# A change to a kernel

A Trainium2 kernel in raw Bass. Each change is traced through the code before it is run; then its result is given, and at the end why.

## The inputs

From the reference program:

~~~python
D_MODEL = 1024
BATCH = 1
SEQ = 512
DEPTH = 1
CHUNK = 64
EPS = 1e-6
ATT_HEADS = 16
ATT_KV_HEADS = 2
HEAD_DIM = 64
ATT_GROUP = ATT_HEADS // ATT_KV_HEADS
ATT_WIDTH = ATT_HEADS * HEAD_DIM
KV_WIDTH = ATT_KV_HEADS * HEAD_DIM
WINDOW = 128
WINDOW_CHUNKS = WINDOW // CHUNK
KEY_BLOCK = (WINDOW_CHUNKS + 1) * CHUNK
ROPE_DIM = HEAD_DIM // 4
ROPE_THETA = 500000.0
SG_BLOCK = 128
SG_GROUPS = 8
SG_WIDTH = 1024
SG_GROUP_WIDTH = SG_WIDTH // SG_GROUPS
N_BRANCHES = 2
IN_SIZES = [ATT_WIDTH, KV_WIDTH, KV_WIDTH, ATT_WIDTH,
            SG_WIDTH, SG_WIDTH, SG_WIDTH,
            N_BRANCHES * D_MODEL]
IN_WIDTH = int(sum(IN_SIZES))
IN_SPLITS = [int(s) for s in np.cumsum(IN_SIZES)[:-1]]
N_META = 16
D_MIX = D_MODEL
D_POOL = D_MIX // 4
POOL_WINDOWS = (2, 4, 8, 16)
POOL_GROUPS = len(POOL_WINDOWS)
POOL_GW = D_POOL // POOL_GROUPS
D_CONV = D_MIX // 4
CONV_K = 31
D_RNN = D_MIX - D_POOL - D_CONV
RG_HEADS = 8
RG_HD = D_RNN // RG_HEADS
RG_CONV_K = 4
RG_C = 8.0
def setup_inputs(seed=0):
    out = dict(first_inputs(seed))
    for name, value in second_inputs(seed + 1).items():
        if name != "x":
            out[name + "_2"] = value
    return out
def setup_inputs(seed=0):
    import zlib
    import numpy as np
    out = dict(_drawn_inputs(seed))
    spreads = {}
    factors = {'b_merge': 23.925,
     'att_sinks': 48.332,
     'sg_ln_g': 8.0,
     'sg_ln_b': 40.453,
     'convb_dw_b_2': 5.869,
     'convb_ln_g_2': 3.67,
     'convb_ln_b_2': 8.0,
     'rg_b_a_2': 62.499,
     'rg_b_x_2': 42.084,
     'sg_b': 3.02}
    for name, (base, spread) in spreads.items():
        noise = np.random.default_rng([zlib.crc32(name.encode()), seed]).standard_normal(out[name].shape)
        drawn = base * np.exp(spread * noise) if base else spread * noise
        out[name] = __import__('jax').numpy.asarray(drawn.astype(out[name].dtype))
    for name, factor in factors.items():
        out[name] = (out[name] * factor).astype(out[name].dtype)
    return out
~~~

## The kernel

This version passes the check below. Parts that the changes do not touch are left out, as marked.

~~~python
import concourse.bass as bass
from concourse import mybir
from contextlib import ExitStack
F32 = mybir.dt.float32
R32 = mybir.dt.float32r
ALU = mybir.AluOpType
ACT = mybir.ActivationFunctionType
AX = mybir.AxisListType
D = 1024
S = 512
NM = 16
SM = S + NM
# ... lines 13 to 21 left out
    def done(self, name, key=None, by=1):
        kind = self.kind(name)
        if kind not in self.sems:
            self.sems[kind] = self.new_sem("s_" + kind)
        self.count[kind] = self.count.get(kind, 0) + by
        self.value[name, key] = self.count[kind]
        return self.sems[kind], by
class Waits:
    def __init__(self, engine, book):
        self.engine, self.book, self.passed = engine, book, {}
    def wait_ge(self, name, key=None):
        kind = self.book.kind(name)
        value = self.book.value[name, key] if key is not None else self.book.count[kind]
        if self.passed.get(kind, 0) < value:
            self.passed[kind] = value
            self.engine.wait_ge(self.book.sems[kind], value)
# ... lines 38 to 44 left out
    def wait_ge(self, name, key=None):
        pass
def weight_blocks():
    blocks, tiles = [], []
    def cols(nm, r0, c0, n, kk=8, per=2):
        for c in range(n):
            tiles.extend((len(blocks), i) for i in range(per))
            blocks.append((nm, r0, c0 + 1024 // kk * per * c, kk, per))
# ... lines 53 to 88 left out
P11, P_7, P_5, P12, P_6, P_3, P_4 = range(7)
def build(nc, t):
    with ExitStack() as ctx:
# ... lines 92 to 101 left out
        P = sb("P", [128, 2048])
# ... lines 103 to 215 left out
        OT, Z = (F.rearrange("p (t c) -> p t c", t=4) for F in (F1f, X[:].rearrange("p k n -> p (k n)")))
        Hl_flat = Hl[:].rearrange("p k n -> p (k n)")
        by4 = lambda ap: ap.rearrange("p (k n) -> p k n", k=4)
        by2 = lambda ap: ap.rearrange("p (k n) -> p k n", k=2)
        x_parts = [tuple(by4(a[:, c:c + 1024]) for c in (o, o + 1024))
                   for a, o in ((Hl_flat, 0), (Hl_flat, 2048), (x_part, 0))]
        x_sum = by4(tmpf[:, 2048:3072])
        x_sum7 = by4(x_sum_7[:])
        quarters = {(0, 0): F2f[:, 0:2048], (1, 0): F2f[:, 2048:4096], (0, 1): w12_w22[:, 0:2048],
                    (1, 1): tmpf[:, 0:2048]}
        w_sum3 = [by2(P[:, 1024:2048]), by2(w12_w22[:, 2048:3072])]
        acc = [by2(F4f[:, 1024 * i:1024 * i + 1024]) for i in range(4)]
        acc_of = {P11: 0, P_7: 1, P_5: 2, P_6: 3}
        gl = P[:, 0:1024]
        R3, R4 = sm[:, 176:180], sm[:, 180:184]
        ssq, v4 = sm[:, 146:154], sm[:, 154:162]
        blocks, tiles = weight_blocks()
        n_tiles = len(tiles)
        def raw_block(blk):
            _, _, _, kk, per = blocks[blk]
            return raw[:, blk % 2].rearrange("p k n -> p (k n)")[:, 0:1024 * per].rearrange("p (k n) -> p k n", k=kk)
        def quarter(q, r, h):
            return by2(quarters[q, r][:, 1024 * h:1024 * h + 1024])
        def raw_tile(j):
            blk, i = tiles[j]
            if blk is None:
                _, n, h = i
                if n == P_7:
                    return w_sum3[h]
                return quarter(*{P11: (0, 0), P12: (1, 0), P_3: (1, 1)}.get(n, (0, 1)), h)
            n = 1024 // blocks[blk][3]
            return raw_block(blk)[:, :, n * i:n * i + n]
        def tile_rows(j):
            return 2 if tiles[j][0] is None else blocks[tiles[j][0]][3]
        def w_place(part, j):
            m = j - J_UP - 8
            w = (whi, wlo)[part][:, (j if m < 0 else J_UP + 6 + m % 5) % 3].rearrange("p k n -> p (k n)")
            if m >= 0 and m % 5 < 2:
                w = w_more[:, m % 5, part]
            return w.rearrange("p (k n) -> p k n", k=tile_rows(j))
        def w_hi(j):
# ... lines 257 to 262 stand in the diff
            return max(j for j in range(n_tiles) if tiles[j][0] == blk)
        def pair_banks(j):
            return (0, 1) if (j - J_IN2) % 2 == 0 else (2, 3)
        def up_tile(part, n):
            return J_UP + 22 * part + n
        def down_tile(part, n, h):
            return J_UP + 22 * part + 8 + 2 * n + h
        def up_bank(part, n):
            if part == 0 and n < 2:
                return 4 + n
            return 2 * ((9 * part + n // 2) % 2) + n % 2
        def down_bank(part, n, r):
            if n in (P_3, P_4):
                return (4 if n == P_3 else 6) + r
            return 2 * ((9 * part + 4 + n) % 2) + r
        def x_half(rows, features):
            return X[:, 4 * features:4 * features + 4, 256 * rows:256 * rows + 256]
        def x_operand(n):
            return {P11: x_half(0, 0), P_7: x_sum7, P12: x_half(0, 1), P_4: x_half(1, 1)}.get(n, x_sum)
        def x_slot(part, n):
            return x_parts[(7 * part + n) % 3]
        def y_half(rows, cols):
            return OT[:, 2 * rows:2 * rows + 2, 512 * cols:512 * cols + 512]
        def slot(u):
            return tmp[:, u % 7, 0:512]
        U_Q, U_ZA, U_PV, U_GATE, U_GS, U_SGO, U_META = 2, 10, 18, 34, 42, 50, 58
        def slot_free(u):
            u -= 7
            if u < U_Q:
                return ("k_low", 1) if u == 0 else ("v_turned", 0)
            if U_GATE <= u < U_GS:
                n = u - U_GATE
                return "drained", J_GATE + 4 * (n // 2) + 2 + n % 2
            for name, first in (("meta_low", U_META), ("sg_added", U_SGO), ("gs_gate", U_GS), ("half_sum", U_PV),
                                ("za", U_ZA), ("q_low", U_Q)):
                if u >= first:
                    return name, u - first
        def sync_program(e, w):
            def load_block(blk):
                nm, r0, c0, kk, per = blocks[blk]
                src = t[nm][0][r0:r0 + 128 * kk, c0:c0 + 1024 // kk * per].rearrange("(k p) n -> p k n", p=128)
                if blk >= 2:
                    w.wait_ge("lo", last_tile(blk - 2))
                e.dma_start(raw_block(blk), src).then_inc(*b.done(f"raw_in{blk % 2}", blk, 16))
            def load_first(h):
                nm, r0, c0, _, _ = blocks[0]
                src = t[nm][0][r0 + 512 * h:r0 + 512 * h + 512, c0:c0 + 256].rearrange("(k p) n -> p k n", p=128)
                e.dma_start(raw_block(0)[:, 4 * h:4 * h + 4], src).then_inc(*b.done(f"first_in{h}", 0, 16))
# ... lines 311 to 325 left out
            for nm in ("final_g", "mix_norm_g_2", "mlp_norm_g_2", "final_norm_g_2", "b_merge", None, "pool_scale_2",
# ... lines 327 to 331 left out
                src = t[nm] if len(t[nm].shape) == 1 else t[nm][0]
                n = src.shape[0] // 128
                e.dma_start(rows[1][at_row:at_row + n], src.rearrange("(k p) -> k p", p=128)).then_inc(
                    *b.done("vec_in", at_row, 16))
                at_row += n
            for c in range(4):
                e.dma_start(rows[1][88 + 4 * c:92 + 4 * c], t["rg_conv_w_2"][0][:, 128 * c:128 * c + 128]).then_inc(
                    *b.done("vec_in", ("rw", c), 16))
            for c in range(2):
                e.dma_start(rows[2][31 * c:31 * c + 31], t["convb_dw_w_2"][0][:, 128 * c:128 * c + 128]).then_inc(
                    *b.done("vec_in", ("cw", c), 16))
            w.wait_ge("mean_square", 0)
            e.dma_start(mt, t["meta_tokens_2"]).then_inc(*b.done("meta_in", 0, 16))
            for blk in range(4, 27):
                load_block(blk)
            w.wait_ge("att_low", 7)
            row = lambda ap: ap.rearrange("(a n) -> a n", a=1).broadcast_to([128, 1024])
            e.dma_start(wraw.rearrange("p (g j) -> p g j", g=8), t["sg_w"][0].rearrange("g i j -> i g j")).then_inc(
                *b.done("sg_in", 0, 16))
            e.dma_start(gbc, row(t["sg_ln_g"][0])).then_inc(*b.done("sg_in", 1, 16))
            e.dma_start(bbc, row(t["sg_ln_b"][0])).then_inc(*b.done("sg_in", 2, 16))
            e.dma_start(bsb, row(t["sg_b"][0].rearrange("g i -> (g i)"))).then_inc(*b.done("sg_in", 3, 16))
            for blk in range(27, 35):
                load_block(blk)
            w.wait_ge("small_zero", 0)
            for a, nm in enumerate(("rg_w_a_2", "rg_w_x_2")):
                for h in range(2):
                    src = t[nm][0].rearrange("(c h) i j -> h i c j", h=2)[h]
                    e.dma_start(wab[64 * h:64 * h + 64, a, :, 64 * h:64 * h + 64], src).then_inc(
                        *b.done("small_in", (a, h), 16))
            for h in range(2):
                src = t["pool_w_2"][0].rearrange("(c h) i j -> h i c j", h=2)[h]
                e.dma_start(wpl[64 * h:64 * h + 64, :, 64 * h:64 * h + 64], src).then_inc(
                    *b.done("small_in", (2, h), 16))
            e.dma_start(wpw, t["convb_pw_w_2"][0].rearrange("(c p) n -> p c n", p=128)).then_inc(
                *b.done("small_in", "all", 16))
            w.wait_ge("gated", 3)
            e.dma_start(xn2, x_v).then_inc(*b.done("x_again_in", 0, 16))
            first_up = len(blocks) - 16
            for blk in range(35, first_up):
                load_block(blk)
            def load_quarter(part, q, r):
# ... lines 374 to 379 stand in the diff
                load_block(up + 1)
                if part == 0:
                    w.wait_ge("conv_in_low", 1)
                    load_quarter(0, 0, 0)
                    load_quarter(0, 1, 0)
                    w.wait_ge("conv_products", 1)
# ... lines 386 to 397 stand in the diff
                    load_quarter(part, 1, 1)
                    w.wait_ge(*low_ready(down_tile(part - 1, P_4, 1)))
                    load_quarter(part, 0, 1)
                load_block(up + 2)
# ... lines 402 to 407 stand in the diff
                cut = 512 if i < 3 else 640
                w.wait_ge("scaled_left", i)
                e.dma_start(out_v[:, i, 0:cut], Z[:, i, 0:cut]).then_inc(*b.done("stored", (i, 0), 16))
                if i < 3:
                    w.wait_ge("scaled_right", i)
                    e.dma_start(out_v[:, i, cut:1024], Z[:, i, cut:1024]).then_inc(*b.done("stored", (i, 1), 16))
            w.wait_ge("stored", "all")
        def tensor_program(e, w):
            def product(j, groups, xh, xl, x_ready, ks=range(8), free=(), start=True, stop=True, tail=0, between={}):
                w.wait_ge("hi", j)
                kk = blocks[tiles[j][0]][3]
                ks = list(ks)
                order = []
                for part in (ks[:len(ks) - tail], ks[len(ks) - tail:]):
                    order += [(k, w_hi, x) for k in part for x in (xh, xl)] + [(k, w_lo, xh) for k in part]
                for g, banks in enumerate(groups):
                    for ev in free[g:g + 1]:
                        w.wait_ge(*ev)
                    for n, (k, of, x) in enumerate(order):
                        if (g, n) in between:
                            between[g, n]()
                        w.wait_ge(*x_ready(k))
                        if of is w_lo:
                            w.wait_ge("lo", j)
                        for bk, c0, c1 in banks:
                            mm = e.matmul(ps[:, bk, 0:c1 - c0], of(j)[:, k % kk, 128 * g:128 * g + 128], x[:, k, c0:c1],
                                          start=(start and n == 0), stop=(stop and n == len(order) - 1))
                    mm.then_inc(*b.done("products", (j, g)))
            def by_rows(js, xh, xl, x_ready, banks, free, after=None):
                for i, j in enumerate(js):
                    w.wait_ge("hi", j)
                    ks = (2 * i, 2 * i + 1)
                    order = [(k, w_hi, x) for k in ks for x in (xh, xl)] + [(k, w_lo, xh) for k in ks]
                    turns = ([(n, r) for r in range(4) for n in range(6)] if i in (0, 3)
                             else [(n, r) for n in range(6) for r in range(4)])
                    for n, r in turns:
                        k, of, x = order[n]
                        w.wait_ge(*x_ready(k))
                        if of is w_lo:
                            w.wait_ge("lo", j)
                        if i == 0:
# ... lines 449 to 482 left out
            def first_run(ks, of, xs):
                for i, k, x in [(i, k, x) for k in ks for x in xs for i in (1, 0)]:
                    if of is w_lo:
                        w.wait_ge("lo", ("first", i, k // 2))
                    elif k < 4:
# ... lines 488 to 751 left out
            def residual(n):
# ... lines 753 to 755 left out
                elif n == 1:
# ... lines 757 to 761 left out
            def down(part, n):
                xh, xl = x_slot(part, n)
                kept = n in (P_3, P_4)
                w.wait_ge("a_high", (part, n))
                for h in range(2):
                    j = down_tile(part, n, h)
# ... lines 768 to 786 left out
            def down_free(part, n, r):
                if n == P_4:
                    return "residual_set", 7 - r
                if n == P_3:
                    return "drained", up_tile(0, r)
                if n in (P11, P_7):
                    return "drained", up_tile(part, (4 if n == P11 else 6) + r)
                return "down_out", (part, {P_5: P11, P12: P_7, P_6: P_5}[n], r)
            for part in range(4):
                for n in range(8):
                    if part == 0:
                        free = (("conv_low", n) if n < 2 else ("x1_late", n) if n < 4 else ("x1_late", n - 4) if n < 6
                                else ("drained", up_tile(0, n - 4)))
                    else:
                        free = (("down_out", (part - 1, P12 if n < 2 else P_6, n % 2)) if n < 4 else
                                ("drained", up_tile(part, n - 4)))
                    product(up_tile(part, n), [[(up_bank(part, n), 0, 512)]], A8h, A8l, lambda k: ("u3_low", k), MLP_ORDER,
                            free=[free])
                    if part == 0 and n == 2:
                        mlp_sums()
                    if part == 0 and 3 <= n < 7:
                        residual(2 * n - 6)
                        residual(2 * n - 5)
                for n in range(7 if part < 3 else 6):
                    down(part, n)
            xh, xl = x_slot(3, P_4)
            w.wait_ge("a_low", (3, P_4))
            order = [(k, w_hi, x) for k in range(4) for x in (xh, xl)] + [(k, w_lo, xh) for k in range(4)]
            for r, c0, c1, bk in ((0, 0, 512, 6), (1, 0, 256, 7), (1, 256, 512, down_bank(3, P12, 0))):
                if bk < 4:
                    w.wait_ge("down_out", (3, P12, 0))
                for m, (k, of, x) in enumerate(order):
                    j = down_tile(3, P_4, k // 2)
                    w.wait_ge("hi", j)
                    if of is w_lo:
                        w.wait_ge("w_low", j)
                    mm = e.matmul(ps[:, bk, 0:c1 - c0], x[:, k, 128 * r:128 * r + 128], of(j)[:, k % 2, c0:c1],
                                  start=(m == 0 and bk < 4), stop=(m == 11))
                mm.then_inc(*b.done("last_products", (2 + r, c0 // 256)))
        def scalar_program(e, w):
            def copy(out, src, scale=1.0):
                return e.activation(out, src, ACT.Copy, scale=scale)
            def cast(j):
                blk, i = tiles[j]
                if blk is not None:
                    w.wait_ge(f"raw_in{blk % 2}", blk)
                else:
                    part, n, h = i
# ... lines 835 to 841 stand in the diff
                    w.wait_ge("residual_turned", 7)
                elif before >= 0:
                    group = 1 if tiles[before][0] is None else {8: 0, 4: 1, 2: 3}[tile_rows(before)]
                    w.wait_ge("products", (before, group))
                copy(w_hi(j), raw_tile(j)).then_inc(*b.done("hi", j))
            def x_high(k):
                w.wait_ge("gn_set", 0)
                w.wait_ge("x_turned", k)
                copy(Hh[:, k], ps[:, 4 + k % 4, :], g_n[:, k:k + 1]).then_inc(*b.done("x_high", k))
            def first_high(i):
                w.wait_ge("first_in1", 0)
                copy(whi[:, i, 4:8], raw_block(0)[:, 4:8, 128 * i:128 * i + 128]).then_inc(*b.done("hi", i))
            def identity(key):
                copy(id_r, ident[:]).then_inc(*b.done("id_set", key))
            def table(fn):
                e.activation(sm[:, 107:108], ones[:, 0:1], fn)
            e.dma_start(ident[:], t["c_ident"]).then_inc(*b.done("ident_in", 0, 16))
            e.dma_start(rows[0][0:8], t["norm_g"][0].rearrange("(k p) -> k p", p=128)).then_inc(*b.done("gn_in", 0, 16))
            w.wait_ge("ones_set", 0)
            e.activation(sm[:, 25:26], ones[:, 0:1], ACT.Sqrt)
            w.wait_ge("ident_in", 0)
            identity(0)
            for k in range(8):
                x_high(k)
                if k in (4, 5):
                    first_high(k - 4)
            cast(2)
            w.wait_ge("mean_inverse", 0)
            e.activation(rr, rr, ACT.Sqrt).then_inc(*b.done("row_factor", 0))
            def q_high(k):
                j, e2 = k // 2, k % 2
                w.wait_ge("rotated", k + 1)
                for part in range(2):
                    o, y = 64 * part, q_at(part)[:, j, :, e2]
                    src = slot(U_Q + k)[o:o + 64].rearrange("p (n c) -> p n c", n=8)
                    copy(y[o:o + 64], src).then_inc(*b.done("q_high", (k, part)))
            def v_copies(n):
                o, dst, tg = v_pieces[n]
                w.wait_ge("v_low", 0)
                for i, d in enumerate((0, 64)):
                    copy(dst[d:d + 64], f(vv[o:o + 64])[:, *tg]).then_inc(*b.done("v_copied", 2 * n + i))
# ... lines 883 to 924 left out
            def exps(i):
# ... lines 926 to 931 left out
                for part in range(2):
                    for h in range(2):
                        c0, _, W = span_of(p, h)
                        e.activation(Pf[:, u, part, h, c0:c0 + W], s_b[:, part, h, 0:W], ACT.Exp, bias=ng[:, part, h:h + 1],
# ... lines 936 to 1089 left out
            def decays(c0):
                w.wait_ge("decay", 0)
                for c in (c0, c0 + 1):
# ... lines 1093 to 1097 left out
                for c in (c0, c0 + 1):
# ... lines 1099 to 1101 left out
                for c in (c0, c0 + 1):
# ... lines 1103 to 1105 left out
            def roots(c0):
                for c in (c0, c0 + 1):
# ... lines 1108 to 1243 left out
            def residual(n):
                w.wait_ge("x1_late", 3)
                w.wait_ge("residual_turned", n)
                src = ps[:, 7 - n % 2, :].rearrange("p (t c) -> p t c", t=4)
                copy(OT[:, :, 128 * n:128 * n + 128], src).then_inc(*b.done("residual_set", n))
            def a_high(part, n):
                if n in (P11, P12, P_4):
                    w.wait_ge("act_set", (part, 3 if n == P11 else 7))
                else:
                    w.wait_ge("x_sum", (part, n))
                if (part, n) > (0, 2):
                    before = 7 * part + n - 3
                    w.wait_ge("products", (down_tile(before // 7, before % 7, 1), 1))
# ... lines 1257 to 1272 left out
            def act_square(part, n):
                w.wait_ge("drained", up_tile(part, n))
                e.activation(X[:, n], X[:, n], ACT.Square).then_inc(*b.done("act_set", (part, n)))
            for n in range(3, 8):
                if n < 6:
                    cast(up_tile(0, n) + 2)
# ... lines 1279 to 1285 left out
            cast(down_tile(0, P11, 0))
            act_square(0, 5)
            cast(down_tile(0, P11, 1))
            act_square(0, 6)
            for h in range(2):
                cast(down_tile(0, P_7, h))
            for part in range(4):
                if part:
                    for n in range(8):
                        cast(up_tile(part, n) + 4)
# ... lines 1296 to 1300 left out
                for i in range(14):
                    j = down_tile(part, 0, 0) + i + 4
                    if j < n_tiles:
                        cast(j)
                    for n in {1: (P_5,), 2: (P12,), 4: (P_6,), 7: (P_3,), 8: (P_4,)}.get(i, ()):
                        a_high(part, n)
            def square(r, c0, n, o, total):
                return e.activation(F2f[:, o:o + n], OT[:, r, c0:c0 + n], ACT.Square, accum_out=total)
            def last_square(r, i, c0, n):
                w.wait_ge("last_added", (r, i))
                total = R3[:, 0:1] if i else ssq[:, 2 * r + 1:2 * r + 2]
                square(r, c0, n, 2048 + 512 * r + c0 % 512, total).then_inc(*b.done("last_square", (r, i)))
# ... lines 1313 to 1333 left out
        def vector_program(e, w):
            def step():
                return b.done("vector_step")
            def low(out, src, high):
                return e.tensor_tensor(out, src, f(high), ALU.subtract)
# ... lines 1339 to 1402 left out
            def q_low(k):
                j, e2 = k // 2, k % 2
                for part in range(2):
                    o, x, y = 64 * part, 64 - 64 * part, q_at(part)[:, j, :, e2]
                    src = slot(U_Q + k)[o:o + 64].rearrange("p (n c) -> p n c", n=8)
                    w.wait_ge("q_high", (k, part))
                    low(y[x:x + 64], src, y[o:o + 64]).then_inc(*b.done("q_low", k if part else (k, 0)))
# ... lines 1410 to 1433 left out
            e.tensor_copy(vec[:, 88:150], ps[:, 6, 128:190]).then_inc(*b.done("vec_set", 0))
# ... lines 1435 to 1461 left out
            for o in range(2):
                src = by_head[64 * o:64 * o + 64, :, o].broadcast_to([64, 4, 2, 2])
                e.tensor_copy(sinks4[64 * o:64 * o + 64], src).then_inc(*b.done("sinks_set", o))
# ... lines 1465 to 1479 left out
            def values(i):
# ... lines 1481 to 1486 left out
                for part in (1, 0):
                    o = 64 * part
                    src = ps[o:o + 64, 3, 256 * part:256 * part + 256].rearrange("p (t e n) -> p t e n", t=2, e=2)
# ... lines 1490 to 1492 left out
                    e.tensor_tensor(dst, src, dst, ALU.mult).then_inc(*b.done("att_out", (i, 0) if part else i))
# ... lines 1494 to 1587 left out
            for h in range(2):
                o, c0 = 64 * h, 64 * h
                e.tensor_copy(wt[o:o + 64, :, 0, c0:], w4[o:o + 64, :, c0:]).then_inc(*step())
                w.wait_ge("vector_step")
                low(wt[o:o + 64, :, 1, c0:], w4[o:o + 64, :, c0:], wt[o:o + 64, :, 0, c0:]).then_inc(
# ... lines 1593 to 1769 left out
            def pool_mix(c):
                bufs = pool_buf
                src, lo = pl[:, c], 1
# ... lines 1773 to 1775 left out
                for n, d in enumerate(steps):
# ... lines 1777 to 1779 left out
                    if d == steps[-1]:
                        e.scalar_tensor_tensor(dst[:, 16:SM], src[:, 16 - d:SM - d], p_on, src[:, 16:SM], ALU.mult,
                                               ALU.add).then_inc(*step())
                    else:
                        e.tensor_tensor(dst[:, lo:SM], src[:, lo:SM], src[:, lo - d:SM - d], ALU.add).then_inc(*step())
                    src, lo = dst, lo + 2 * d
                w.wait_ge("vector_step")
                e.scalar_tensor_tensor(pl[:, c, 16:SM], src[:, 16:SM], p_r[c], pl[:, c, 16:SM], ALU.mult,
# ... lines 1788 to 1926 left out
                w.wait_ge("u3_high", m)
                e.scalar_tensor_tensor(A8l[:, m], F3[:, m], g_u[:, m:m + 1], f(A8h[:, m]), ALU.mult,
                                       ALU.subtract).then_inc(*b.done("u3_low", m))
            for m in (4, 0):
                x1_late(m)
                x1_late(m + 1)
                u3_low(m)
                x1_late(m + 2)
                u3_low(m + 1)
                x1_late(m + 3)
                u3_low(m + 2)
                u3_low(m + 3)
            for n in range(1, 8):
                w.wait_ge("mlp_square", n)
                if n > 1:
                    w.wait_ge("mlp_sum", n - 1)
                e.tensor_tensor(sq[2], sq[2], sq[n % 2], ALU.add).then_inc(*b.done("mlp_sum", n))
            w.wait_ge("mlp_sums_high", 0)
            low(sums_l, sq[2], sums_h).then_inc(*b.done("mlp_sums_low", 0))
            w.wait_ge("mlp_row_sums", 0)
            e.tensor_scalar(RB, ps[:, 6, :], 1.0 / D, EPS, ALU.mult, ALU.add).then_inc(*b.done("mlp_mean", 0))
            w.wait_ge("mlp_mean", 0)
            e.reciprocal(RB, RB).then_inc(*b.done("mlp_inverse", 0))
            def act(part, n):
                j = up_tile(part, n)
                if n == 0:
                    w.wait_ge(*(("a_low", (part - 1, P_4)) if part else ("products", (J_UP - 1, 3))))
                w.wait_ge("products", (j, 0))
                w.wait_ge("mlp_factor", 0)
                e.scalar_tensor_tensor(X[:, n], ps[:, up_bank(part, n), :], 0.0, RB, ALU.max, ALU.mult).then_inc(
                    *b.done("drained", j))
            def x_sums(part, n):
                one, other, old = {P_7: (x_half(1, 0), x_half(0, 0), None), P_5: (x_half(1, 0), x_half(1, 1), None),
                                   P_6: (x_half(0, 0), x_sum, P_5), P_3: (x_half(0, 1), x_sum, P_6)}[n]
                w.wait_ge("act_set", (part, 3 if n == P_7 else 7))
                if old is not None:
                    w.wait_ge("a_low", (part, old))
                elif part:
                    w.wait_ge("a_low", (part - 1, P_3))
                e.tensor_tensor(x_operand(n), one, other, ALU.subtract).then_inc(*b.done("x_sum", (part, n)))
# ... lines 1967 to 1988 stand in the diff
                low(w_lo(j), raw_tile(j), w_hi(j)).then_inc(*b.done("w_low", j))
            def add(y, x, op=ALU.add):
                e.tensor_tensor(y, y, x, op).then_inc(*step())
                w.wait_ge("vector_step")
            def out(part, n):
                for r in range(2):
                    bank = ps[:, down_bank(part, n, r), :]
                    y = y_half(0, 0)[:, r] if n == P12 else acc[acc_of[n]][:, r]
                    w.wait_ge("products", (down_tile(part, n, 1), r))
                    signal = b.done("down_out", (part, n, r))
                    if n != P12 and part == 0:
                        e.tensor_copy(y, bank).then_inc(*signal)
                    else:
                        w.wait_ge(*(("down_out", (part - 1, n, r)) if part else ("residual_set", 7)))
                        e.tensor_tensor(y, bank, y, ALU.add).then_inc(*signal)
            def last_out(n):
                for r in range(2):
                    bank = ps[:, down_bank(3, n, r), :]
                    w.wait_ge("products", (down_tile(3, n, 1), r))
                    signal = b.done("down_out", (3, n, r))
                    if n == P_6:
                        w.wait_ge("down_out", (3, P11, r))
                        e.tensor_tensor(acc[3][:, r], bank, acc[0][:, r], ALU.subtract).then_inc(*signal)
                        continue
                    if n in (P11, P12):
                        y, y2 = y_half(0, 0)[:, r], None
                    else:
                        y, y2 = y_half(1, 1)[:, r], y_half(1, 0)[:, r] if n == P_7 else y_half(0, 1)[:, r]
                    w.wait_ge("vector_step")
                    e.tensor_tensor(y, y, bank, ALU.add).then_inc(*(signal if n == P12 else step()))
                    if n == P11:
                        e.tensor_copy(acc[0][:, r], bank).then_inc(*signal)
                    elif n != P12:
                        e.tensor_tensor(y2, y2, bank, ALU.subtract if n == P_7 else ALU.add).then_inc(*signal)
            def spread_sums():
                add(acc[3], acc[0], ALU.subtract)
                add(y_half(0, 0), acc[0])
                add(acc[2], acc[3])
                add(y_half(0, 1), acc[2])
                add(y_half(1, 1), acc[2])
                add(y_half(1, 1), acc[1])
                add(y_half(1, 0), acc[1], ALU.subtract)
                add(y_half(1, 0), acc[3], ALU.subtract)
            for part in range(4):
                send = last_out if part == 3 else lambda n, part=part: out(part, n)
                for n in range(4):
                    act(part, n)
# ... lines 2036 to 2047 stand in the diff
                for i in range(4):
                    w_low(part, i)
                act(part, 7)
# ... lines 2051 to 2063 stand in the diff
                w_low(part, 8)
# ... lines 2065 to 2074 stand in the diff
                w_low(part, 13)
                send(P12)
                send(P_6)
            def times_g(r, c0, n, name, key):
                e.tensor_tensor(Z[:, r, c0:c0 + n], OT[:, r, c0:c0 + n], gl[:, c0:c0 + n], ALU.mult).then_inc(
                    *b.done(name, key))
            def first_mean(r):
                w.wait_ge("first_square", r)
                e.tensor_scalar(v4[:, r:r + 1], ssq[:, 2 * r:2 * r + 1], 1.0 / D, EPS, ALU.mult, ALU.add).then_inc(
                    *b.done("first_mean", r))
            def last_add(r, i, bk, c0, n):
                y = OT[:, r, c0:c0 + n]
                w.wait_ge(*(("products", (down_tile(3, P_3, 1), r)) if r < 2 else ("last_products", (r, i))))
                e.tensor_tensor(y, ps[:, bk, 0:n], y, ALU.add).then_inc(*b.done("last_added", (r, i)))
                w.wait_ge("last_added", (r, i))
                times_g(r, c0, n, "last_times", r if (r, i) != (3, 0) else (r, i))
            def last_mean(r, i):
                so_far, mean = v4[:, r:r + 1], v4[:, 4 + r:5 + r]
                last = r < 3 or i == 1
                total = R3[:, 0:1] if i else ssq[:, 2 * r + 1:2 * r + 2]
                w.wait_ge("last_square", (r, i))
                w.wait_ge(*(("vector_step",) if i else ("first_mean", r)))
                e.scalar_tensor_tensor(mean if last else so_far, total, 1.0 / D, so_far, ALU.mult, ALU.add).then_inc(
                    *step())
                if last:
                    w.wait_ge("vector_step")
                    e.reciprocal(mean, mean).then_inc(*b.done("final_inverse", r))
            def scale_left(r):
                cut = 512 if r < 3 else 640
                w.wait_ge("final_factor", r)
                w.wait_ge("first_times", r)
                w.wait_ge("last_times", r)
                e.tensor_scalar(Z[:, r, 0:cut], Z[:, r, 0:cut], R4[:, r:r + 1], None, ALU.mult).then_inc(
                    *b.done("scaled_left", r))
            w.wait_ge("down_out", (3, P_6, 1))
            add(y_half(0, 1), acc[3])
            w.wait_ge("final_g_in", 0)
            for r in range(2):
                times_g(r, 0, 512, "first_times", r)
            e.tensor_tensor(y_half(1, 1), y_half(1, 1), acc[3], ALU.add).then_inc(*b.done("y22_set", 0))
            add(y_half(1, 0), acc[3], ALU.subtract)
# ... lines 2116 to 2135 left out
        def gpsimd_program(e, w):
            def first_low(i, h):
                w.wait_ge(*(("hi", i) if h else ("first_hi_v", i)))
                for part in range(2 * h, 2 * h + 2):
                    k = slice(2 * part, 2 * part + 2)
                    ins = e.tensor_tensor(wlo[:, i, k], raw_block(0)[:, k, 128 * i:128 * i + 128], f(whi[:, i, k]),
                                          ALU.subtract)
                    ins.then_inc(*b.done("lo", ("first", i, part)))
                if h:
                    b.value["lo", i] = b.count["lo"]
            def low(j):
                kk = tile_rows(j)
                n = 1024 // kk
                if low_ready(j)[0] != "lo":
                    return
                w.wait_ge("hi", j)
                for part in range(4):
                    cut = ((slice(part * kk // 4, (part + 1) * kk // 4), slice(None)) if kk >= 4
                           else (slice(None), slice(part * n // 4, (part + 1) * n // 4)))
                    ins = e.tensor_tensor(w_lo(j)[:, *cut], raw_tile(j)[:, *cut], f(w_hi(j))[:, *cut], ALU.subtract)
                ins.then_inc(*b.done("lo", j))
            def lows(j0, j1):
                for j in range(j0, j1):
                    low(j)
            def probs(i):
                u, W = i % 2, 128 if i < 4 else 256
                rb = at_small(i)[6].rearrange("p b (t o) -> p b t o", o=1).broadcast_to([128, 2, 2, W])
                w.wait_ge("softmax", i)
                e.tensor_tensor(Pf[:, u, :, :, 0:W], Pf[:, u, :, :, 0:W], rb, ALU.mult).then_inc(*b.done("probs", i))
            def gated(i):
                t8 = t1.rearrange("p (g i) -> p g i", g=8)
                w.wait_ge("zu_set", 7)
                w.wait_ge("sg_mixed", (i, 1))
                for g in range(0, 8, 2):
                    u = F4[:, g:g + 2, 128 * i:128 * i + 128]
                    ins = e.tensor_tensor(u, u, t8[:, g:g + 2], ALU.mult)
                ins.then_inc(*b.done("gated", i))
            def side(c, k):
                m = 8 * c + k - TAPS - 1
                w.wait_ge("side", (c, k))
                if k > TAPS + 1:
# ... lines 2177 to 2182 stand in the diff
            first_low(1, 1)
            lows(2, 20)
            for i in range(16):
                probs(i)
                low(20 + i)
            lows(36, 53)
            for i in range(3):
                gated(i)
                lows(53 + 2 * i, 55 + 2 * i)
            gated(3)
            lows(59, 86)
            side(0, 23)
            low(86)
            side(0, 24)
            side(0, 25)
            low(87)
            side(0, 26)
            low(88)
            side(0, 27)
            low(89)
            side(0, 28)
            side(0, 29)
            lows(90, 92)
            side(0, 30)
            low(92)
            side(1, 23)
            lows(93, 96)
            side(1, 24)
            side(1, 25)
            low(96)
            side(1, 26)
            side(1, 27)
            low(97)
            side(1, 28)
# ... lines 2217 to 2223 stand in the diff
        gpsimd_program(CountOnly(), NoWaits())
        tensor_program(CountOnly(), NoWaits())
        b.restart()
        block = ctx.enter_context(nc.Block())
        @block.sync
        def _(e):
            sync_program(e, Waits(e, b))
        @block.scalar
        def _(e):
            scalar_program(e, Waits(e, b))
        @block.vector
        def _(e):
            vector_program(e, Waits(e, b))
        @block.gpsimd
        def _(e):
            gpsimd_program(e, Waits(e, b))
        @block.tensor
        def _(e):
            tensor_program(e, Waits(e, b))
_INS = ["x", "norm_g", "w_in", "b_merge", "att_sinks", "sg_w", "sg_b", "sg_ln_g", "sg_ln_b", "w_att_out", "w_sg_out",
        "w_o", "final_g", "meta_tokens_2", "mix_norm_g_2", "w_in_2", "pool_w_2", "pool_scale_2", "convb_dw_w_2",
        "convb_dw_b_2", "convb_ln_g_2", "convb_ln_b_2", "convb_pw_w_2", "rg_conv_w_2", "rg_conv_b_2", "rg_w_a_2",
        "rg_b_a_2", "rg_w_x_2", "rg_b_x_2", "rg_lambda_2", "w_out_2", "mlp_norm_g_2", "w_up_2", "w_down_2",
        "final_norm_g_2"]
def constants():
    import numpy as np
    f = np.float32
    half = 8
    inv = f(500000.0) ** (-(np.arange(half, dtype=f) * f(2.0)) / f(16))
    ang = np.arange(S, dtype=f)[:, None] * inv[None, :].astype(f)
    cos, sin = np.cos(ang).astype(f), np.sin(ang).astype(f)
    rope = np.zeros((128, 2, S), f)
    rope[:, 0, :] = 1
    for h in range(2):
        for i in range(half):
            for j in range(2):
                rope[64 * h + 8 * j + i, 0, :] = cos[:, i]
                rope[64 * h + 8 * j + i, 1, :] = sin[:, i] * f(2 * j - 1)
    return {"c_ident": np.eye(128, dtype=f), "c_rope": rope}
def kernel(**inputs):
    import numpy as _np
# ... lines 2265 to 2279 left out
~~~

## The check

Each version is built for the chip and then run in the instruction-level simulator with its race detector on. The run must end, and the outputs must be finite and agree with the reference within bounds. A version can fail by a data race, a semaphore race, a deadlock, NaN or inf, wrong values, a read of memory that it has not written, or a refusal by the build. The simulator fills memory that was never written with NaN and refuses most reads of bytes that still belong to an earlier tile. The race detector takes semaphore waits and drains, with what follows from them, as order. Queue order serves between TensorE's matmuls and transposes, except in the row-tile case below; on another engine it does not order a compute instruction's write after an earlier compute instruction's read, whatever the distance. It also counts as data races, when nothing orders them, two engines on one PSUM bank and 32-partition quadrant, reads included; two matmuls from different row tiles of one tiling mode into one bank and quadrant; and two Pool instructions in which different Q7 cores both read or both write the same 16 partitions, the cores being counted from each operand's start partition. A wait on an engine's compute instruction covers its earlier compute instructions. Most reads of SBUF or PSUM bytes last written under another tensor's name are refused, padding included.

## Change 1, to the kernel above

~~~diff
--- before.py
+++ after.py
@@ -257,6 +257,8 @@
             return w_place(0, j)
         def w_lo(j):
             return w_place(1, j)
+        def w_sum_name(n, h):
+            return f"w_sum7{h}" if n == P_7 else f"w_sum{h}"
         def low_ready(j):
             return ("w_low" if tiles[j][0] is None else "lo"), j
         def last_tile(blk):
@@ -374,6 +376,12 @@
                 src = t["w_down_2"][0][1024 * part + 512 * q:1024 * part + 512 * q + 512, 512 * r:512 * r + 512]
                 e.dma_start(by4(quarters[q, r]), src.rearrange("(k p) n -> p k n", p=128)).then_inc(
                     *b.done(f"quarter{q}{r}_in", part, 16))
+            def load_7(part):
+                for h in range(2):
+                    r0 = 1024 * part + 256 * h
+                    src = t["w_down_2"][0][r0:r0 + 256, 512:1024]
+                    e.dma_start(w_sum3[h], src.rearrange("(k p) n -> p k n", p=128)).then_inc(
+                        *b.done("quarter7_in", (part, h), 16))
             for part in range(4):
                 up = first_up + 4 * part
                 load_block(up)
@@ -386,12 +394,14 @@
                     load_quarter(0, 0, 1)
                     load_quarter(0, 1, 1)
                 else:
-                    w.wait_ge("w_sum5", (part - 1, 1))
+                    w.wait_ge(*low_ready(down_tile(part - 1, P11, 0)))
                     w.wait_ge(*low_ready(down_tile(part - 1, P11, 1)))
                     load_quarter(part, 0, 0)
+                    w.wait_ge(*low_ready(down_tile(part - 1, P_7, 0)))
+                    w.wait_ge(*low_ready(down_tile(part - 1, P_7, 1)))
+                    load_7(part)
                     w.wait_ge(*low_ready(down_tile(part - 1, P12, 0)))
                     w.wait_ge(*low_ready(down_tile(part - 1, P12, 1)))
-                    w.wait_ge("w_sum4", (part - 1, 1))
                     load_quarter(part, 1, 0)
                     w.wait_ge(*low_ready(down_tile(part - 1, P_3, 0)))
                     w.wait_ge(*low_ready(down_tile(part - 1, P_3, 1)))
@@ -402,6 +412,7 @@
                 load_block(up + 3)
                 if part == 0:
                     w.wait_ge("mlp_mean", 0)
+                    load_7(0)
                     row = t["final_norm_g_2"].rearrange("(a n) -> a n", a=1).broadcast_to([128, 1024])
                     e.dma_start(gl, row).then_inc(*b.done("final_g_in", 0, 16))
             for i in range(4):
@@ -835,7 +846,7 @@
                     if n in (P11, P12, P_3):
                         w.wait_ge(f"quarter{int(n != P11)}{int(n == P_3)}_in", part)
                     else:
-                        w.wait_ge({P_7: "w_sum7", P_5: "w_sum5", P_6: "w_sum6", P_4: "w_sum4"}[n], (part, h))
+                        w.wait_ge(w_sum_name(n, h), (part, n))
                 m = j - J_UP - 8
                 before = j - 5 if m >= 2 else j - 3
                 if m in (0, 1):
@@ -1967,22 +1978,6 @@
             def a_low(part, n):
                 w.wait_ge("a_high", (part, n))
                 low(x_slot(part, n)[1], x_operand(n), x_slot(part, n)[0]).then_inc(*b.done("a_low", (part, n)))
-            def w_sum(part, n, h):
-                out = w_sum3[h] if n == P_7 else quarter(0, 1, h)
-                if n == P_7:
-                    w.wait_ge("quarter01_in", part)
-                    w.wait_ge("quarter11_in", part)
-                    if part:
-                        w.wait_ge(*low_ready(down_tile(part - 1, P_7, h)))
-                elif n == P_5:
-                    w.wait_ge("w_sum7", (part, h))
-                    w.wait_ge("quarter00_in", part)
-                else:
-                    w.wait_ge("quarter10_in", part)
-                    w.wait_ge(*low_ready(down_tile(part, P_5 if n == P_6 else P_6, h)))
-                other = {P_7: (1, 1), P_5: (0, 0), P_6: (1, 1), P_4: (1, 0)}[n]
-                name = {P_7: "w_sum7", P_5: "w_sum5", P_6: "w_sum6", P_4: "w_sum4"}[n]
-                e.tensor_tensor(out, quarter(0, 1, h), quarter(*other, h), ALU.add).then_inc(*b.done(name, (part, h)))
             def w_low(part, i):
                 j = down_tile(part, 0, 0) + i
                 w.wait_ge("hi", j)
@@ -2036,12 +2031,8 @@
                 x_sums(part, P_7)
                 act(part, 4)
                 a_low(part, P11)
-                w_sum(part, P_7, 0)
-                w_sum(part, P_7, 1)
                 act(part, 5)
                 a_low(part, P_7)
-                w_sum(part, P_5, 0)
-                w_sum(part, P_5, 1)
                 act(part, 6)
                 if part == 3:
                     spread_sums()
@@ -2051,13 +2042,11 @@
                 x_sums(part, P_5)
                 w_low(part, 4)
                 a_low(part, P_5)
-                w_sum(part, P_6, 0)
                 w_low(part, 5)
                 send(P11)
                 x_sums(part, P_6)
                 w_low(part, 6)
                 a_low(part, P12)
-                w_sum(part, P_6, 1)
                 send(P_7)
                 w_low(part, 7)
                 a_low(part, P_6)
@@ -2065,10 +2054,8 @@
                 x_sums(part, P_3)
                 send(P_5)
                 w_low(part, 9)
-                w_sum(part, P_4, 0)
                 a_low(part, P_3)
                 w_low(part, 10)
-                w_sum(part, P_4, 1)
                 w_low(part, 11)
                 w_low(part, 12)
                 a_low(part, P_4)
@@ -2177,6 +2164,18 @@
                     w.wait_ge("side_added", m - 1)
                 e.tensor_tensor(side_sum[c], side_sum[c], tmp[:, 2 + m % 3, 0:512], ALU.add).then_inc(
                     *b.done("side_added", m))
+            def w_sum(part, n, h):
+                q, r = {P_7: (1, 1), P_5: (0, 0), P_6: (1, 1), P_4: (1, 0)}[n]
+                if n == P_7:
+                    w.wait_ge("quarter7_in", (part, 1))
+                elif n == P_5:
+                    w.wait_ge("quarter01_in", part)
+                else:
+                    w.wait_ge(*low_ready(down_tile(part, P_5 if n == P_6 else P_6, h)))
+                r0, c0 = 1024 * part + 512 * q + 256 * h, 512 * r
+                src = t["w_down_2"][0][r0:r0 + 256, c0:c0 + 512].rearrange("(k p) n -> p k n", p=128)
+                e.dma_start(w_sum3[h] if n == P_7 else quarter(0, 1, h), src, accum_op=ALU.add).then_inc(
+                    *b.done(w_sum_name(n, h), (part, n), 16))
             first_low(1, 0)
             first_low(0, 0)
             first_low(0, 1)
@@ -2217,7 +2216,17 @@
             low(98)
             side(1, 29)
             side(1, 30)
-            lows(99, n_tiles)
+            lows(99, up_tile(0, 5))
+            for part in range(4):
+                for n in (P_7, P_5):
+                    for h in range(2):
+                        w_sum(part, n, h)
+                lows(up_tile(part, 5), up_tile(part, 8))
+                for n in (P_6, P_4):
+                    for h in range(2):
+                        w_sum(part, n, h)
+                if part < 3:
+                    lows(up_tile(part + 1, 0), up_tile(part + 1, 5))
         sync_program(CountOnly(), NoWaits())
         scalar_program(CountOnly(), NoWaits())
         vector_program(CountOnly(), NoWaits())
~~~

### Trace

1. Hunks in order.
- `w_sum_name`: semaphore names `w_sum70/71` for P_7, `w_sum0/1` for the rest.
- `load_7`: two sync DMAs per part into `w_sum3[h]`, on `quarter7_in`.
- Sync, later parts: drops the waits on `w_sum5` and `w_sum4`; adds P11 h0 and both P_7 halves; calls `load_7(part)`.
- Sync, part 0: `load_7(0)` after `mlp_mean`.
- `cast`: waits `w_sum_name(n, h)`, key `(part, n)`.
- Vector: `w_sum` and its eight calls per part go.
- Pool: `w_sum` becomes an accumulating DMA into `w_sum3[h]` or `quarter(0, 1, h)`; the tail `lows(99, n_tiles)` is cut into ranges with the DMAs between.

2. Are the values the same? The old P_7 sum was quarter(0,1) + quarter(1,1). `load_7` takes rows 1024·part+256h to +256, columns 512:1024. Quarter (0,1) was loaded as four 128-row blocks and half h holds blocks 2h and 2h+1, the same 256 rows. Both sides are [128, 2, 512]. The DMA then adds r0 = 1024·part+512+256h, c0 = 512: quarter (1,1), half h. P_5 adds (0,0), P_6 adds (1,1) and P_4 adds (1,0), each on the running `quarter(0, 1, h)`, as before. All are ADD, so the values agree.

3. Is the accumulating DMA legal? The Trainium skill's DMA page ties per-element accumulate to SWDGE, which is GpSimd, and `e` here is the Pool engine. A cast is not involved: `quarters[0, 1]` and `gl` (same tensor `P` as `w_sum3[0]`) are already filled by sync DMAs from DRAM, which cannot cast, and `w_sum3[1]` lies in `w12_w22` too. The destination names each element once. Runs are 512 elements, 256 per DMA.

4. That page also warns that an accumulate reads its destination and writes it later, so every other access of those bytes needs a semaphore. P_7: `w.wait_ge("quarter7_in", (part, 1))` is the total of both loads, 32 for part 0 and 64 for part 1, so both have landed. P_5: `quarter01_in` of the part, one DMA, 16 per part. P_6 h0: `low_ready(down_tile(part, P_5, 0))`, which is `w_low`. That vector instruction waited `hi` of the same tile, and the scalar cast waited `w_sum0` for (part, P_5). So the previous accumulate landed and both readers, cast and `w_low`, finished. P_4 does the same behind P_6. These are closed.

5. Reloads. `load_7(1)` waits `w_low` of both P_7 tiles of part 0; besides the accumulating DMAs, which the cast had waited for, their readers are the cast and `w_low` only. `load_quarter(1, 0, 0)` waits both P11 tiles; quarter (0,0) was also read by the old P_5 sum, but that addend now comes from DRAM, so dropping `w_sum5` leaves no reader uncovered. Quarter (1,0) is read by P12 only, and its two waits stay. Quarter (1,1) is read by P_3 only. Quarter (0,1) is reloaded after `w_low` of (P_4, 1), the vector engine's last of that part; a wait on it covers its earlier ones, P_4 h0 included, and through `hi` the last accumulates.

6. Can a wait be met by the wrong increments? `w_sum0` gets 16 for (0, P_5), 32 for (0, P_6), 48 for (0, P_4), 64 for (1, P_5). The DMA for 32 is issued only after the scalar has passed 16, by step 4; the one for 64 follows `quarter01_in` of part 1, issued after `w_low` of P_4. h0 and h1 have separate names, so two flights do not mix. `w_sum70` and `w_sum71` step once a part, each behind `quarter7_in`. The two loads on `quarter7_in` share a semaphore, but only their total is awaited. The mapping `kind` is left out; the printed names give no clash.

7. First write of `w_sum3` in part 0. Formerly the vector engine wrote it after `act(0, 4)`; now sync writes it after `mlp_mean`, earlier. Could an older reader remain? `mlp_mean` stands behind `mlp_row_sums` on PE and all earlier vector work; the neighbouring `gl` half of `P` is filled at the same point. RB stays live past the old write too, so it does not lie there. Some earlier users of `P[:, 1024:2048]` and `w12_w22[:, 2048:3072]` are in lines left out, or use names that are defined there; nothing printed shows a read of them between the two points.

8. Deadlock, part 0. Pool runs `lows(99, up_tile(0, 5))`, tiles 0 to 4 of the part, then waits `quarter7_in`. Sync gets there after blocks up+2 and up+3, which need `lo` of tiles 1 and 3, both done, and after `mlp_mean`. That needs PE's `mlp_sums()`, which follows the product of tile 2 and does not need tile 5. The scalar's `cast` of tile 7 waits the product of tile 4, whose `lo` is done. So Pool proceeds, then gives `lo` 5 to 7.

9. Then Pool blocks on `w_low` of P_5 (i = 4, 5) and of P_6 (i = 8, 9). These need casts whose `w_sum` DMAs were already issued, and down products, whose tiles use `w_low` and not Pool. Sync's first two blocks of part 1 need `lo` of tiles 5 and 7 of part 0, given before. Casts at i = 8, 9 wait P_4's sums, issued after `w_low` 8 and 9, which the vector reaches without P_4's casts. No cycle.

10. Part 1: Pool does `lo` of tiles 0 to 4. Tile 4 is in block up+2, which sync loads after P_4's `w_low` and `lo` of tile 1. `hi` of tile 4 waits the product of part 0's last down tile, which needs nothing later. Then `quarter7_in` and `quarter01_in` of part 1 have been issued by sync beforehand. Tiles 5 to 7 follow, and `act(1, 5)` waits their products. The last part is the same, and `if part < 3` ends it.

11. Are any `lo` skipped or doubled? Ranges cover up tiles 0–4, 5–7 of each part. Positions 8 to 21 are down tiles, where `low` returns since `low_ready(j)[0]` is `w_low`. Nothing is lost, provided J_UP+5 is at least 99, which the layout of the input widths (58 tiles for the first matrix alone) makes plausible; the exact J_UP is left out.

12. Removed vector waits: the quarter waits there only guarded the sums. `w_low` still gets its order from `hi`, and the scalar still waits `quarter00_in`, `quarter10_in` and `quarter11_in` for P11, P12 and P_3.

13. Weighing: the riskiest access is the earlier first write of `w_sum3` in part 0, held by `w.wait_ge("mlp_mean", 0)`; the accumulates are held by the `w_low` and `quarter` waits. No fault follows from the printed lines, so the version is expected to pass, with the unseen earlier users of those bytes and `kind` as the remaining doubt.

Verdict before the run: it passes the check (chance of passing: 82 in 100).

### Result

The version passed the check. It also gave the right result on a Trainium2 chip.

## Why change 1 passed

A near version failed with a data race:

~~~text
RaceCondition: Single-core race (core 0)
WRITE(P) without proper synchronization with prior op READ(P) which is DVE instruction #683, but this WRITE is only synchronized with DVE instructions through #681. The current op is SDMA packets on HWDGE queue of SP (qSPDynamicHW) engines 0,1,2,3,4,5,6,7,8,9,10,11,12,13,14,15 (#104 on engine 0).
[cut]
~~~

From that version to this one:

~~~diff
--- before.py
+++ after.py
@@ -394,5 +394,4 @@
                     load_quarter(0, 0, 1)
                     load_quarter(0, 1, 1)
-                    load_7(0)
                 else:
                     w.wait_ge(*low_ready(down_tile(part - 1, P11, 0)))
@@ -414,4 +413,5 @@
                 if part == 0:
                     w.wait_ge("mlp_mean", 0)
+                    load_7(0)
                     row = t["final_norm_g_2"].rearrange("(a n) -> a n", a=1).broadcast_to([128, 1024])
                     e.dma_start(gl, row).then_inc(*b.done("final_g_in", 0, 16))
~~~

The weakest place is the first write of `w_sum3[h]` in part 0. Change 1 moves it from a vector sum behind `act(part, 4)` to a sync DMA. `w_sum3[0]` is `by2(P[:, 1024:2048])`, so `load_7(0)` writes tensor `P`, which earlier phases also use. It stands directly behind `w.wait_ge("mlp_mean", 0)`, an increment that the vector engine makes after its `u3_low` and `mlp_sum` work. The check's rule decides: a wait on an engine's compute instruction covers its earlier compute instructions.

The near version differs only in calling `load_7(0)` before that wait, after `load_quarter(0, 1, 1)`. The last printed wait ahead of it there is `w.wait_ge("conv_products", 1)`. The message reports an SP-queue WRITE of `P` against a READ by DVE instruction #683, ordered only through #681. The write is `load_7(0)` with h = 0: it is the only write of `P` that the two versions place differently, as h = 1 goes to `w12_w22`. The reader's line is not printed. The `mlp_mean` wait puts the DMA behind that read.

The accumulating DMAs hold too: P_7's waits on the `quarter7_in` total, P_5's on `quarter01_in`, and P_6's and P_4's on the previous `w_low`, whose `hi` wait in turn follows the earlier accumulate. The DMA page requires this, since an accumulate reads its destination and writes it later. The version passed in the simulator and gave the right result on a chip.

The trace in hindsight. The forecast was right. Step 7 decided it: it singled out the earlier first write of `w_sum3` and named `mlp_mean`, the very line that the near version's DMA lacked. Steps 4 to 6 closed the accumulates and reloads. No step's conclusion is false here; step 10 is loose in one clause, since `act(1, 5)` waits only the product of tile 5. Step 6 left `kind` open, step 7 the earlier users of `P` and `w12_w22`, and step 11 guessed that J_UP+5 is at least 99; the pass shows that none of these breaks this version. The near run also confirms that `P` had an earlier vector reader, DVE instruction #683, two past the last one that the near version's DMA was ordered behind.

To carry over. When a buffer's first write moves from a compute engine to a DMA on another queue, find the last reader of those bytes from the earlier phase and check that a wait ahead of the DMA covers it.
